# A change to a kernel

A Trainium2 kernel in raw Bass. Each change is traced through the code before it is run; then its result is given, and at the end why.

## The inputs

From the reference program:

~~~python
D_MODEL = 1024
BATCH = 1
SEQ = 512
DEPTH = 2
N_META = 16
BLOCK = 128
A_HEADS = 8
A_HEAD_DIM = 64
IDX_HEADS = 8
IDX_DIM = 64
TOPK_MAX = 256
N_BUCKETS = 32
MAX_DISTANCE = 128
B_HEADS = 4
B_QK_DIM = 128
B_V_DIM = 256
ROPE_BASE = 10000.0
C_HEADS = 16
C_HEAD_DIM = 64
D_FF = 2816
CONV_WIDTH = 3
EPS = 1e-6
A_Q = A_HEADS * A_HEAD_DIM
A_IQ = IDX_HEADS * IDX_DIM
B_QK = B_HEADS * B_QK_DIM
B_V = B_HEADS * B_V_DIM
EVEN_SPLITS = [A_Q, A_Q, A_Q, A_IQ, IDX_DIM, IDX_HEADS, B_QK, B_QK, B_V, B_V]
EVEN_IN = sum(EVEN_SPLITS)
EVEN_OUT = A_Q + B_V
C_W = C_HEADS * C_HEAD_DIM
ODD_IN = 3 * C_W
DEPTH_2 = 1
HEAD_DIM = 64
FOX_HEADS = 4
FOX_W = FOX_HEADS * HEAD_DIM
CONV_W = 256
CONV_K = 3
MLSTM_HEADS = 4
MLSTM_W = MLSTM_HEADS * HEAD_DIM
MLSTM_CHUNK = 64
SWA_Q_HEADS = 8
SWA_KV_HEADS = 2
SWA_W = SWA_Q_HEADS * HEAD_DIM
SWA_KV_W = SWA_KV_HEADS * HEAD_DIM
WINDOW = 128
Q_BLOCK = 128
REL_BUCKETS = 32
REL_MAX_DIST = 128
N_BRANCH = 4
IN_COLS = sum(SPLIT_SIZES)
def setup_inputs(seed=0):
    out = dict(first_inputs(seed))
    for name, value in second_inputs(seed + 1).items():
        if name != "x":
            out[name + "_2"] = value
    return out
def setup_inputs(seed=0):
    import zlib
    import numpy as np
    out = dict(_drawn_inputs(seed))
    spreads = {}
    factors = {'ffn_conv_b': 5.952,
     'fox_q_gain_2': 6.751,
     'fox_k_gain_2': 8.0,
     'mlstm_i_bias_2': 200.0,
     'mlstm_h_gain_2': 3.963,
     'swa_q_gain_2': 8.0,
     'swa_k_gain_2': 8.0,
     'swa_sinks_2': 171.665,
     'rel_bias_2': 2.968}
    for name, (base, spread) in spreads.items():
        noise = np.random.default_rng([zlib.crc32(name.encode()), seed]).standard_normal(out[name].shape)
        drawn = base * np.exp(spread * noise) if base else spread * noise
        out[name] = __import__('jax').numpy.asarray(drawn.astype(out[name].dtype))
    for name, factor in factors.items():
        out[name] = (out[name] * factor).astype(out[name].dtype)
    return out
~~~

## The kernel

This version passes the check below. Parts that the changes do not touch are left out, as marked.

~~~python
from contextlib import ExitStack, contextmanager
import numpy as np
import concourse.bass as bass
from concourse import mybir
F32 = mybir.dt.float32
F32R = mybir.dt.float32r
ALU = mybir.AluOpType
ACT = mybir.ActivationFunctionType
AX_X = mybir.AxisListType.X
P = 128
D = 1024
KB = D // P
META = 16
SEQ = 512
T1 = META + SEQ
# ... lines 16 to 45 left out
        self.sem, self.made, self.read = sem, Count(), {}
    def by(self, ins, k=1):
        ins.then_inc(self.sem, k)
        self.made.step(k)
# ... lines 50 to 53 left out
    def last(self, eng):
        eng.wait_ge(self.sem, self.made.value())
# ... lines 56 to 89 left out
PLAN = make_plan()
UNITS = PLAN["total"]
LOADS = UNITS // LOADS_UNITS
PARAMS = {}
def lay_params():
    at = 0
    for name, cols in (("g_mix0", 8), ("g_ffn0", 8), ("g_mix1", 8), ("g_ffn1", 8), ("g_final", 8), ("g_attn", 8),
                       ("g_ffn2", 8), ("gn", 8), ("conv0", 4 * FB), ("conv1", 4 * FB), ("conv2", 6), ("fq", 1),
                       ("fk", 1), ("sq", 1), ("sk", 1), ("mh", 2), ("rowbias", 1),
                       ("g_both", 8)):
# ... lines 100 to 108 left out
    for name, cols in (("flip", 128), ("cap", 128), ("blockones", 128), ("stickstart", 544), ("rot", 128),
                       ("cos", 528), ("sin", 528), ("decay", 4 * 528), ("selneg", 512), ("onehot1", 384),
                       ("onehot2", 384), ("sele1", 256), ("sele2", 256), ("selu", 4)):
# ... lines 112 to 118 left out
TRI = 1360
def program(nc, xT, w_all, params, consts, extra, sinks, relb1, relb2, scratch, out):
    ctx = ExitStack()
    with ctx:
# ... lines 123 to 128 left out
        ps = ctx.enter_context(nc.psum_tensor("ps", [P, 8, 512], F32))
# ... lines 130 to 148 left out
        raw = sb("raw", [P, 2, KB, 256])
        wh, wl = sb("wh", [P, 4, KB, P], F32R), sb("wl", [P, 4, KB, P], F32R)
# ... lines 151 to 157 stand in the diff
        def param(name, c=0, rows=P):
            a = PARAMS[name][0] + c
            return par[0:rows, a:a + 1]
# ... lines 161 to 164 left out
        class Cut:
            def __init__(self, at=0, arena=arena):
                self.at, self.arena = at, arena
                self.end = 2 * YW if arena is Yf else ARENA
            def __call__(self, words, rows=P, **dims):
                v = self.arena[0:rows, self.at:self.at + words]
# ... lines 171 to 188 left out
        sq_made, sq_used, rms_sum, rms_std = (signal(n) for n in ("sq_made", "sq_used", "rms_sum", "rms_std"))
# ... lines 190 to 193 left out
        sig = {n: signal(n) for n in (
# ... lines 195 to 197 left out
            "idx_dup_read", "p_scores", "p_lo", "p_logits", "p_exp", "p_scaled", "p_turned", "p_copied", "p_av",
            "p_hi", "row_log", "row_scan", "bc_made", "bc_copied", "m_w", "m_wd", "m_s", "m_a", "m_o", "m_ss",
# ... lines 200 to 206 stand in the diff
        block = ctx.enter_context(nc.Block())
        @contextmanager
# ... lines 209 to 219 left out
        def unit(stage, b, i=0):
            u = stage.first + b
            return u % 4, i * stage.advance + (u // 4 + 1)
        def acc(j, T):
            return ps[:, 2 * j:2 * j + 2, 0:T // 2] if T != T2 else ps[:, 2 * j, :]
        def cols(ap, T):
            return ap.rearrange("p (h n) -> p h n", h=2) if T != T2 else ap
# ... lines 227 to 230 left out
        def pe_first(pe, units, T, before=None, both=False):
            js, ns = unit(*units[3])
            xh, xl = normed(T)
            for group in [(k, units[:3]) for k in range(KB)] + [(k, units[3:]) for k in range(KB)]:
                k = group[0]
                if len(group[1]) == 3:
                    h_ready.take(pe, "pe")
                for stage, b in group[1]:
                    j, n = unit(stage, b)
                    if k == 0:
                        pe.wait_ge(split_ready[j], n)
                        if len(group[1]) == 1:
                            rms_std.take(pe, "pe")
                        elif stage.first + b >= 4:
                            pe.wait_ge(acc_free[j], n - 1)
                    for part, (w, x) in enumerate(((wh, xh), (wh, xl), (wl, xh))):
                        for h, (c0, c1) in enumerate(spans(T, b)):
                            mm = pe.matmul(ps[:, 2 * j + h, 0:c1 - c0], w[:, j, k, :], moving(x, k, c0, c1),
# ... lines 249 to 254 stand in the diff
                        pe.wait_ge(cst_landed, 16)
                    else:
                        pe.wait_ge(acc_free[js], ns - 1)
                    norm_pe(pe, T, js, both)
        def three_products(pe, bank, j, k, x, blk, first, last, T=T1):
# ... lines 260 to 264 left out
        def woven_group(pe, u, k, bank, before, x=None, last=KB - 1, T=T1):
            j, n = u % 4, u // 4 + 1
            if k == 0:
                pe.wait_ge(split_ready[j], n)
                pe.wait_ge(acc_free[before % 4], before // 4 + 1)
# ... lines 270 to 272 left out
        def woven_evac(v, u, bank, dst, scale=1.0):
            v.wait_ge(unit_done[u % 4], u // 4 + 1)
            o, src, r = cols(dst, T1), ps[:, bank:bank + 2, 0:264], cols(rs_view(T1), T1)
            if scale == 1.0:
                ins = v.tensor_tensor(o, src, r, ALU.mult)
            else:
                ins = v.scalar_tensor_tensor(out=o, in0=src, scalar=scale, in1=r, op0=ALU.mult, op1=ALU.mult)
# ... lines 280 to 284 left out
        def pe_units(pe, stage, T, src=None, blocks=tuple(range(KB)), groups=None, only=None, start=0, ready=None):
# ... lines 286 to 310 left out
        def evac_units(v, stage, T, dst, scale=1.0, only=None):
# ... lines 312 to 322 left out
        def evac_trip(v, stage, i, dst, n):
            for b in range(n):
                j, k = unit(stage, b, i)
                v.wait_ge(unit_done[j], k)
                v.tensor_tensor(dst[:, b], acc(j, T2), rs_view(T2), ALU.mult).then_inc(acc_free[j], 1)
        def split_hi(act, j, landed):
            act.wait_ge(raw_landed[j // 2], landed)
            act.activation(wh[:, j], raw[:, j // 2, :, P * (j % 2):P * (j % 2) + P], ACT.Copy).then_inc(hi_split, 1)
        def split_after(act, stage, units, i=0):
# ... lines 332 to 338 left out
        def evac_act(act, stage, T, dst, func, only=None):
# ... lines 340 to 348 left out
        def residual_unit(v, stage, T, off, i, b):
# ... lines 350 to 353 left out
            v.tensor_tensor(x, acc(j, T), x, ALU.add).then_inc(acc_free[j], 1)
        YBLK = {T: (lambda part, T=T: part[:, 0:(KB if T == T1 else 10) * T].rearrange("p (b t) -> p b t", t=T))
                for T in (T1, T2)}
        def norm_views(T, both=False):
            cut = Cut()
            sq, total = cut(4 * T, a=4), cut(T)
            return (sq, total) + ((cut(4 * T, a=4), cut(T)) if both else ())
        def first_rs():
            return Yf[:, KB * T1:KB * T1 + T2]
        def rsqrt(act, done, dst, src, bias, scale):
            acts.by(act.activation(dst, src, ACT.Ln, bias=bias, scale=scale))
            acts.last(act)
            done.by(act.activation(dst, dst, ACT.Exp, scale=-0.5))
        def norm_pe(pe, T, j, both):
            views = norm_views(T, both)
# ... lines 369 to 371 left out
            if both:
                mm = pe.matmul(ps[:, 2 * j + 1, :], ones, views[3], start=True, stop=True)
# ... lines 374 to 385 stand in the diff
                    j, n = unit(stage, b % 4, b // 4)
                    act.wait_ge(acc_free[j], n)
                x = X[:, b, off:off + T]
                n_hi.by(act.activation(normed(T)[0][:, b], norm_cols(x, T), ACT.Copy, scale=param(gain, b)))
                if stage is not None:
                    split_hi(act, j, (n + 1) * 16)
                if b >= 4:
                    sq_used.take(act, "act")
                ins = act.activation(views[0][:, b % 4], x, ACT.Square)
                if both:
                    ins = act.activation(views[2][:, b % 4], x, ACT.Square, scale=param("g_final", b))
                sq_made.by(ins)
            sq_used.take(act, "act", 4)
# ... lines 399 to 407 stand in the diff
            else:
                rsqrt(act, rms_std, cols(rs, T), acc(j, T), eps[:, 0:1], 1.0 / D)
            if then is not None:
                act.preload_act_table(then)
        def norm_dve(v, stage, T, off, gain, first, both=False):
            views = norm_views(T, both)
            xh, xl = normed(T)
            for b in range(KB + 1):
                if b < KB and stage is not None:
                    residual_unit(v, stage, T, off, b // 4, b % 4)
                if b:
# ... lines 419 to 424 left out
                    for sq, total in ((views[0], views[1]), (views[2], views[3]))[:1 + both] if both else (views,):
# ... lines 426 to 429 left out
                        if both and total is views[1]:
# ... lines 431 to 434 left out
            rs = rs_view(T)
            if both:
                sig["rs_first"].take(v, "dve")
                dve.by(v.tensor_tensor(rs, ps[:, 2 * j + 1, :], first_rs(), ALU.mult))
                dve.last(v)
                sig["rs_mean"].by(v.tensor_tensor(rs, rs, first_rs(), ALU.mult))
# ... lines 441 to 449 stand in the diff
            return cut(2 * (T + 2), a=2), cut(2 * TU, a=2), cut(2 * TU, a=2), cut(2 * TU, a=2)
        def ffn_act(act, l):
# ... lines 452 to 454 left out
            for c, (m0, n) in enumerate(CHUNKS):
                st = PLAN[f"ffn{l}_up{c}"]
                counts = [(sig["prod_hi"].made, 2), (sig["g_silu"].made, 2)]
                if conv:
                    counts.append((sig["g_conv"].reader("act"), 2))
                with loop(act, n // 2, counts) as i:
# ... lines 461 to 468 left out
                    for mm in range(2):
                        j, k = unit(st, 2 + mm, i)
                        act.wait_ge(acc_free[j], k)
                        sig["prod_hi"].by(act.activation(
                            YBLK[TU](Yh)[:, bass.ds(i * 2 + mm, 1), :].rearrange("p a n -> p (a n)"), t[:, mm],
                            ACT.Copy))
# ... lines 475 to 479 left out
        def ffn_dve(v, l, off):
# ... lines 481 to 484 left out
            rs = rs_view(T)
# ... lines 486 to 534 left out
        def ffn_pe(pe, l):
            T, TU = FFN_T[l]
            pe_first(pe, [(PLAN[f"ffn{l}_up0"], b) for b in range(4)], T)
            for c, (m0, n) in enumerate(CHUNKS):
                pe_units(pe, PLAN[f"ffn{l}_up{c}"], T, start=(c == 0))
                before = y_ready.reader("pe").value()
# ... lines 541 to 573 left out
        def turn_copy(eng, who, jobs, scale=1.0, between=None, base=6, first=0, centred=None):
# ... lines 575 to 611 left out
        def tables_store(act, tb):
            sig["v_made"].take(act, "act")
            act.activation(tb["vec"][0], ps[0:8, 6, 0:384], ACT.Copy)
            sig["v_copied"].by(act.activation(tb["vec"][1], ps[0:8, 7, 0:384], ACT.Copy))
            sig["v_copied"].last(act)
            for which in range(2):
                act.dma_start(scratch[which], tb["vec"][which]).then_inc(v_written, 16)
# ... lines 619 to 623 left out
        def tables_copy(act, dst):
            sig["tb_made"].take(act, "act")
            sig["tb_copied"].by(act.activation(dst, ps[:, 0:4, :].rearrange("p a b -> p (a b)"), ACT.Copy))
# ... lines 627 to 633 left out
        def tables_product(pe, tb):
            pe.wait_ge(b_landed, 80)
            sig["memset_done"].take(pe, "pe")
            for which in range(2):
                mm = pe.matmul(ps[0:8, 6 + which, 0:384], tb["rel"][which], tb["onehot"][which], start=True, stop=True)
            sig["v_made"].by(mm)
# ... lines 640 to 642 left out
                mm = pe.matmul(ps[:, a, :], flip, hank[:, 512 * a:512 * a + 512], start=True, stop=True)
            sig["tb_made"].by(mm)
# ... lines 645 to 657 stand in the diff
                if fill:
                    fill(n, 0)
                if n < N:
                    c = cases[n]
                    if n:
                        pe.wait_ge(sig["p_logits"].sem, done + n)
# ... lines 664 to 667 left out
                    fill(n, 1)
                if 0 <= n - 2 < N:
# ... lines 670 to 680 stand in the diff
                    m, c = n - 1, cases[n - 1]
                    R = c["R"]
                    pe.wait_ge(sig["p_scaled"].sem, done + m + 1)
                    for hh in range(2):
                        for c0, nk, turned, copied, vals in c["tiles"]:
                            mm = flip_over(pe, turned[hh], p["L"][0:R, m % 2, hh, c0:c0 + nk])
                    sig["p_turned"].by(mm)
        def pairs_act(act, cases, p, done=0, fill=None):
            N = len(cases)
            for n in range(N + 2):
                if fill:
                    fill(n, 0)
                if n < N:
                    c, a = cases[n], n % 2
                    R, K = c["R"], c["K"]
                    act.wait_ge(sig["p_logits"].sem, done + n + 1)
                    for hh in range(2):
                        lg = p["L"][0:R, a, hh, 0:K]
                        ins = act.activation(lg, lg, ACT.Exp, bias=p["nm"][0:R, a, hh:hh + 1],
                                             accum_out=p["sm"][0:R, a, hh:hh + 1])
                    if c["sink"] is not None:
                        ins = act.activation(p["es"][:, a], p["es"][:, a], ACT.Exp)
                    sig["p_exp"].by(ins)
                if fill:
                    fill(n, 1)
# ... lines 706 to 712 stand in the diff
                    for dst, src in c["copies"]:
                        ins = act.activation(dst, src, ACT.Copy)
                    sig["p_copied"].by(ins)
        def pairs_dve(v, cases, p, done=0, fill=None, between=None):
            N = len(cases)
            for n in range(N + 2):
                if fill:
                    fill(n, 0)
                if n < N:
                    c, a = cases[n], n % 2
                    R, K = c["R"], c["K"]
                    v.wait_ge(sig["p_scores"].sem, done + n + 1)
                    if n >= 2:
                        v.wait_ge(sig["p_turned"].sem, done + n - 1)
                    for hh in range(2):
                        ins = v.tensor_tensor_reduce(
                            out=p["L"][0:R, a, hh, 0:K], in0=c["src"][hh], in1=c["add"][hh], scale=1.0,
# ... lines 730 to 732 left out
                    if c["sink"] is None:
# ... lines 734 to 742 left out
                if n < N:
                    if between:
                        between(n)
                    v.wait_ge(sig["p_exp"].sem, done + n + 1)
                    if c["sink"] is not None:
                        dve.by(v.tensor_tensor(p["sm"][:, a], p["sm"][:, a], p["es"][:, a], ALU.add))
                        dve.last(v)
                    dve.by(v.reciprocal(p["rc"][0:R, a], p["sm"][0:R, a]))
                    dve.last(v)
                    for hh in range(2):
                        probs = p["L"][0:R, a, hh, 0:K]
                        ins = v.tensor_scalar(probs, probs, p["rc"][0:R, a, hh:hh + 1], None, ALU.mult)
                    sig["p_scaled"].by(ins)
# ... lines 756 to 762 stand in the diff
            iq, ikk = cut(4 * T1, b=4), cut(T1)
            w = Cut()
            rq, rk = w(2 * T1, b=2), w(2 * T1, b=2)
            at = cut.at
            rvT = cut(4 * T1, b=4)
            hank = Cut(at)(2048)
            at = cut.at
            V = cut(5 * 512, t=5)
            w = Cut(at)
            flip = w(128)
            onehot, vec = [w(384, rows=33) for _ in range(2)], [w(384, rows=8) for _ in range(2)]
            relu = Cut(at)(4 * 512, a=2, h=2)
# ... lines 775 to 781 stand in the diff
            split = Cut(cut.at, arena_r)
# ... lines 783 to 789 stand in the diff
                masks.append(A[:, a:a + P * i + META])
            heads = lambda t: t.rearrange("p (h c) -> p h c", h=8)
            return dict(q=YBLK[T1](Yf[:, 0:YW])[:, 4:8], k=YBLK[T1](Yf[:, YW:2 * YW])[:, 4:8], iq=iq, ikk=ikk, rq=rq,
                        rk=rk, rvT=rvT, V=V, relu=relu, masks=masks, p=p, vT=vT, iwT=iwT, cap=cap, TBh=heads(TBh),
                        TBl=heads(TBl), TBhl=(TBh, TBl), ident_r=ident_r, iwt=iwt, m8=m8, PTm=PTm,
                        tables=dict(rel=rel, onehot=onehot, vec=vec, hank=hank, flip=flip))
        def head(a, h, c0, c1):
            return a[64 * (h % 2):64 * (h % 2) + 64, h // 2, c0:c1]
        QTILE = [(0, META)] + [(META + P * i, META + P * i + P) for i in range(4)]
        def dsa_cases(d):
            cases = []
            for i, (q0, q1) in enumerate(QTILE):
                R, K = q1 - q0, P * i + META
                for b in range(4):
                    scores, src, tiles = [], [], []
                    for part in range(4):
                        for hh in range(2):
                            h = 2 * b + hh
                            bank = S_BANK + hh if i < 4 or hh == 0 else F_BANK
                            sc = both(bank) if i == 4 else ps[:, bank, :]
                            ql = head(d["q"], h, q0, q1)
                            one = d["ident_r"][0:R, 0:R]
                            if part == 0:
                                src.append(sc[0:R, 0:K])
                            if part == 0 and i:
                                scores.append((sc[0:R, 0:P * i], ql, head(d["k"], h, META, META + P * i), True))
                            if part == 1:
                                scores.append((sc[0:R, P * i:K], ql, head(d["k"], h, 0, META), i in (0, 4)))
                            for TB in (d["TBh"], d["TBl"]):
                                if part == 2 and i:
                                    w = min(2, i) * P
                                    scores.append((sc[0:R, P * i - w:P * i], one, TB[:, h, 2 * P - w:2 * P], False))
                                if part == 3 and i < 2:
                                    a = (P, P - META)[i]
                                    scores.append((sc[0:R, P * i:K], one, TB[0:R, h, a:a + META], False))
                    for s in range(i):
# ... lines 826 to 836 stand in the diff
                    cases.append(dict(R=R, K=K, scores=scores, src=src, add=[add, add], tiles=tiles, copies=copies,
                                      yh=YBLK[T1](Yh)[:, b, q0:q1], yl=YBLK[T1](Yl)[:, b, q0:q1], sink=None))
# ... lines 839 to 842 left out
        def dsa_v_jobs(d):
            return [([(d["vT"][:, b, q0:q1], P * b) for b in range(4)], [(q1 - q0, (0, 512), d["V"][0:q1 - q0, i])])
# ... lines 845 to 852 left out
        def dsa_pe(pe):
            d = dsa_views()
            pe_first(pe, [(PLAN["a_iq"], b) for b in range(4)], T1, before=sig["v_copied"])
# ... lines 856 to 926 left out
        def dsa_dve(v):
# ... lines 928 to 933 left out
            v.tensor_tensor(cols(d["iwT"], T1), w[64:72], r[64:72], ALU.mult).then_inc(acc_free[j], 1)
            ROUNDS = (KEEP - META) // 8
            def top_k(i, r0, r1):
# ... lines 937 to 946 left out
                if r1 == ROUNDS:
                    dve.by(v.tensor_scalar(rest, rest, TAKEN_LIMIT, NEG, ALU.is_gt, ALU.mult))
                    dve.by(v.memset(d["masks"][i][:, P * i:P * i + META], 0.0))
# ... lines 950 to 954 left out
            for tick in range(TICKS):
# ... lines 956 to 958 left out
                if tick == 10:
                    turn_copy(v, "dve", dsa_turns(d), base=0)
                    sig["idx_dup"].take(v, "dve")
                    sig["idx_dup_read"].by(v.tensor_copy(cols(d["ikk"][64:128], T1), ps[64:128, 2:4, 0:264]))
                    turned_all(v, "dve")
                if tick in INDEX:
# ... lines 965 to 970 stand in the diff
                        if b == 0 and hh == 0:
                            ins = v.tensor_scalar(A, r, w, None, ALU.mult)
# ... lines 973 to 978 left out
                    elif m >= 8:
# ... lines 980 to 1001 left out
        def ret_views():
            cut = Cut()
            q, k = cut(2 * T1, b=2), cut(2 * T1, b=2)
            vT1 = Cut(0)(4 * T1, b=4)
            AT = cut(2 * TRI, b=2)
            vT0 = Cut(5 * T1)(4 * T1, b=4)
            V, G = cut(5 * 512, t=5), cut(4 * T1, b=4)
# ... lines 1009 to 1026 left out
        def ret_fill_pe(pe, u, k, ks):
            before = PLAN["b_g0"].first + 2 if u == PLAN["b_q1"].first else u - 1
# ... lines 1029 to 1096 left out
        def ret_first_pe(pe):
# ... lines 1098 to 1100 left out
            for n in range(4):
                if n == 1:
                    pe.wait_ge(sig["p_lo"].sem, 20)
# ... lines 1104 to 1295 left out
        PAIRS = 8
        STEPS = 3 * PAIRS
# ... lines 1298 to 1308 left out
        CQK = PLAN["c_qk"]
        UB = 2 * unit(CQK, 0)[0]
        Z_BANK = [(UB + 2) % 8, (UB + 4) % 8]
        A_BANK = (UB + 6) % 8
        assert unit(PLAN["c_out"], 0)[0] * 2 == UB
        def stick_views():
            cut = Cut()
            V = cut(5 * 1024, t=5)
# ... lines 1317 to 1322 left out
            AT, AX = cut(2 * 512, h=2), cut(384)
# ... lines 1324 to 1353 left out
        def stick_z(pe, n):
            b, x = n // 3, n % 3
            q, k = stick_qk(b)
            bank = Z_BANK[n % 2]
            if x == 0:
                before, filled = unit(CQK, 2 * b + 1)
                pe.wait_ge(acc_free[before], filled)
# ... lines 1361 to 1366 left out
        def stick_turn(pe, d, m):
            x, bank = m % 3, Z_BANK[m % 2]
            w, a = STEP_WIDTH[x], d["keep"][x]
            pe.wait_ge(sig["a_made"].sem, m + 1)
            if x == 2:
                pe.wait_ge(sig["lead_lo"].sem, m // 3 + 1)
            for at, *cols_ in STEP_EXTRA[x]:
                for hh in range(2):
                    pe.transpose(ps[:, A_BANK, cols_[hh]:cols_[hh] + P], a[:, hh * w + at:hh * w + at + P], ident)
            for slot, at in enumerate(STEP_SLOTS[x]):
                for hh in range(2):
                    mm = pe.transpose(ps[:, bank + hh, P * slot:P * slot + P], a[:, hh * w + at:hh * w + at + P], ident)
            sig["a_turned"].by(mm)
# ... lines 1380 to 1385 stand in the diff
                c0, c1 = (0, LEAD) if t < 0 else (LEAD + P * t, LEAD + P * t + P)
                for i, (s, slot) in enumerate(tiles):
                    for hh in range(2):
                        if slot == "e0":
                            a = d["AX"][:, P * hh:P * hh + P]
                        elif slot == "e1":
                            a = d["AX"][:, 256 + 124 * hh:256 + 124 * hh + LEAD]
                        else:
                            a = d["AT"][:, hh, P * slot:P * slot + P]
                        mm = pe.matmul(o_sums(slice(64 * hh, 64 * hh + 64), c0, c1),
                                       d["V"][:, s, P * b + 64 * hh:P * b + 64 * hh + 64], a,
                                       start=(i == 0), stop=(i == len(tiles) - 1), skip_group_check=True)
            sig["o_used"].by(mm)
        STICK_FILL = [(2, 2), (2, 4), (4, 2)]
        def stick_pe(pe):
# ... lines 1401 to 1407 left out
            turn_pe(pe, v_jobs(d["vT"], d["V"], T1, 8), lambda n: after[n] and stick_group(pe, *after[n]))
# ... lines 1409 to 1440 left out
        def stick_act(act):
# ... lines 1442 to 1446 left out
            turn_copy(act, "act", v_jobs(d["vT"], d["V"], T1, 8),
                      between=lambda n: n == 5 and split_after(act, CQK, (0,)))
            split_after(act, CQK, (1,))
            for n in range(STEPS + 2):
                b, x = n // 3, n % 3
                if n < STEPS:
                    w, bank = STEP_COLS[x], Z_BANK[n % 2]
                    act.wait_ge(sig["z_made"].sem, n + 1)
                    if n >= 2:
                        act.wait_ge(sig["a_turned"].sem, n - 1)
                    for out, sign, at in ((d["keep"], 1.0, 0), (d["rest"], -1.0, 1)):
                        ins = act.activation(by_head(out[x], x, at)[:, :, 0:w], ps[:, bank:bank + 2, 0:w], ACT.Sigmoid,
                                             scale=sign)
                        if x == 1:
                            ins = act.activation(by_head(out[2], 2, at)[:, :, 512:528], ps[:, bank:bank + 2, 400:416],
                                                 ACT.Sigmoid, scale=sign)
                    sig["s_made"].by(ins)
                if 0 <= n - 1 < STEPS:
                    m, bank = n - 1, Z_BANK[(n - 1) % 2]
                    act.wait_ge(sig["a_turned"].sem, m + 1)
# ... lines 1467 to 1475 stand in the diff
                    split_after(act, CQK, (2 * b + 1,))
                if x == 1 and n >= 4:
                    act.wait_ge(sig["o_used"].sem, n - 1)
                    sig["oT_hi"].by(act.activation(rest_cols(Yh, b - 1), o_sums(slice(0, P), LEAD, T3), ACT.Copy))
                if x == 2 and n < STEPS:
                    act.wait_ge(sig["o_used"].sem, n - 1)
                    sig["lead_hi"].by(act.activation(lead_cols(Yh, b), o_sums(slice(0, P), 0, LEAD), ACT.Copy))
# ... lines 1483 to 1488 stand in the diff
            v.memset(d["V"][:, 4], 0.0)
            evac_units(v, PLAN["c_v"], T1, d["vT"][:, :, ::-1], only=range(4, 8))
            turn_copy(v, "dve", v_jobs(d["vT"], d["V"], T1, 8), between=lambda n: n == 4 and stick_evac(v, 0))
# ... lines 1492 to 1498 left out
            for n in range(STEPS + 2):
                b, x = n // 3, n % 3
                if x and b + 1 < PAIRS:
                    stick_evac(v, 2 * (b + 1) + x - 1)
                if n < STEPS:
# ... lines 1504 to 1509 stand in the diff
                if x == 1 and n >= 4:
                    v.wait_ge(sig["oT_hi"].sem, b)
                    sig["oT_lo"].by(v.tensor_tensor(rest_cols(Yl, b - 1), o_sums(slice(0, P), LEAD, T3),
                                                    rest_cols(Yh, b - 1).bitcast(F32), ALU.subtract))
                if x == 2 and n < STEPS:
# ... lines 1515 to 1520 stand in the diff
        WOVEN = PLAN["woven"].first
        WOVEN_GROUPS = [(WOVEN + u, k) for u in range(PLAN["woven"].units) for k in range(KB)]
        def fill_bank(u):
            return F_BANK + (u - WOVEN) % 2
        def fill_pe(pe, u, k):
            before = u - 2 if u >= WOVEN + 2 else max(x for x in range(WOVEN) if x % 4 == F_BANK // 2)
            woven_group(pe, u, k, fill_bank(u), before, T=T2)
# ... lines 1528 to 1530 left out
        def fill_dve(v, u, k):
            if k == KB - 1:
                dst, scale = fill_outs()[u - WOVEN]
                v.wait_ge(unit_done[u % 4], u // 4 + 1)
                src = ps[:, fill_bank(u), :]
                if scale == 1.0:
                    ins = v.tensor_tensor(dst, src, rs_view(T2), ALU.mult)
                else:
                    ins = v.scalar_tensor_tensor(out=dst, in0=src, scalar=scale, in1=rs_view(T2), op0=ALU.mult,
# ... lines 1540 to 1548 left out
        def b2_views():
# ... lines 1550 to 1561 left out
            return dict(
                consts, rows=at(0, T2, rows=68), M=at(512, T2, rows=4), u=at(1024, T2, rows=4),
# ... lines 1564 to 1574 left out
                G=blocks(13312, 13824, 0, 512, 1024, 15360, 14336, 14848),
# ... lines 1576 to 1604 left out
        def fox_cases(d):
            cases = []
            for t in range(4):
                for b in range(2):
# ... lines 1609 to 1615 left out
                    tiles = [(P * s, P, [ps[:, T_BANK + hh, P * s:P * s + P] for hh in range(2)],
# ... lines 1617 to 1619 left out
                    cases.append(dict(
                        R=P, K=K, scores=scores, src=[ps[:, hh, 0:K] for hh in range(2)],
                        add=[d["NC"][:, 2 * b + hh, 0:K] for hh in range(2)], tiles=tiles,
                        copies=[(d["f_PT"][:, :, 0:K], ps[:, T_BANK:T_BANK + 2, 0:K])],
                        yh=YBLK[T2](Yh)[:, b, q0:q0 + P], yl=YBLK[T2](Yl)[:, b, q0:q0 + P], sink=None))
# ... lines 1625 to 1656 left out
        def fox_act(act, fill):
# ... lines 1658 to 1672 left out
            bias = par[64:68, PARAMS["rowbias"][0]:PARAMS["rowbias"][0] + 1]
# ... lines 1674 to 1740 left out
                    sig["mo_den"].by(v.tensor_scalar(d["mo"], d["mo"], CAP, 1.0, ALU.min, ALU.add))
            pairs_dve(v, fox_cases(d), fox_pairs(d), DSA_STEPS, fox_fill(fill), between)
        MP = [(b, s) for b in range(2) for s in range(4)]
        def mlstm_turns(d):
            rows = [(d["u"][:, P * t:P * t + P], 4 * t) for t in range(4)]
# ... lines 1746 to 1769 left out
        def mlstm_pe(pe, fill):
            d = b2_views()
            pe.wait_ge(sig["p_lo"].sem, DSA_STEPS + FOX_STEPS)
# ... lines 1773 to 1797 left out
        def mlstm_w(act, d, n):
# ... lines 1799 to 1802 left out
            for hh in range(2):
                h = 2 * b + hh
                ins = act.activation(d["W"][:, n % 2, hh, 0:T2 - P * s], d["NC"][:, h, P * s:T2], ACT.Exp,
                                     bias=d["ue"][:, 4 * s + h:4 * s + h + 1])
            sig["m_w"].by(ins)
        def mlstm_square(act, d, b):
            act.wait_ge(sig["m_den"].sem, b + 1)
# ... lines 1810 to 1865 left out
        def mlstm_h(v, d, b):
# ... lines 1867 to 1872 left out
            sig["m_den"].by(v.tensor_tensor(d["dn"], den, d["dn"], ALU.max))
            v.wait_ge(sig["m_rd"].sem, b + 1)
            sig["m_h"].by(v.tensor_tensor(d["h"], ps[:, O_AT, :], d["dn"], ALU.mult))
        def mlstm_y(v, d, b):
            v.wait_ge(sig["mo_done"].sem, 1)
# ... lines 1878 to 1908 left out
        def swa_cases(d):
            cases = []
            sink = d["sink"].rearrange("p (a b) -> p b a", a=2)
            for b in range(4):
                for t in range(4):
# ... lines 1914 to 1919 left out
                    tiles = [(P * a, P, [ps[:, T_BANK + hh, P * a:P * a + P] for hh in range(2)],
# ... lines 1921 to 1923 left out
                    cases.append(dict(
                        R=P, K=K, scores=scores, src=[ps[:, hh, 0:K] for hh in range(2)],
                        add=[d["TB"][:, b + 4 * hh, 256 - K:256] for hh in range(2)], tiles=tiles,
                        copies=[(d["s_PT"][:, :, 0:K], ps[:, T_BANK:T_BANK + 2, 0:K])], sink=sink[:, b],
                        yh=YBLK[T2](Yh)[:, 6 + b, q0:q0 + P], yl=YBLK[T2](Yl)[:, 6 + b, q0:q0 + P]))
# ... lines 1929 to 2008 left out
        def merge_pe(pe):
            d = b2_views()
            pe.wait_ge(sig["p_lo"].sem, DSA_STEPS + FOX_STEPS + SWA_STEPS)
# ... lines 2012 to 2014 left out
            before = y_ready.reader("pe").value()
# ... lines 2016 to 2021 left out
            for b, ks in ready + [(b, range(8)) for b in range(4, 8)]:
                for k in ks:
                    if b == 0:
                        pe.wait_ge(y_ready.sem, before + k + 1)
# ... lines 2026 to 2045 left out
        def merge_dve(v):
            d = b2_views()
            t, MG = d["t"], d["MG"]
            for i in range(4):
                if i:
                    st = PLAN[f"gates{i}"]
                    for b in range(8):
                        j, n = unit(st, b)
                        v.wait_ge(unit_done[j], n)
                        v.tensor_tensor(d["G"][b], acc(j, T2), rs_view(T2), ALU.mult).then_inc(acc_free[j], 1)
# ... lines 2056 to 2082 left out
        def _(sp):
# ... lines 2084 to 2103 left out
            sp.dma_start(blocks[:, 0:4], X[:, 0:4, META:META + T2]).then_inc(out_stored, 16)
            for b in range(4):
                j, n = unit(last, b, 1)
                sp.wait_ge(acc_free[j], n)
                sp.dma_start(blocks[:, 4 + b], X[:, 4 + b, META:META + T2]).then_inc(out_stored, 16)
            sp.wait_ge(out_stored, 5 * 16)
        @block.gpsimd
        def _(pool):
            pool.memset(eps[:, 0:1], EPS).then_inc(pool_zero, 1)
            pool.memset(eps[:, 1:2], 64 * EPS).then_inc(pool_zero, 1)
# ... lines 2114 to 2118 left out
            split_lo(0)
            with pool.Fori(1, UNITS // 4) as i:
# ... lines 2121 to 2127 stand in the diff
                ret_pe(pe, g, Fill(lambda u, k, ks: ret_fill_pe(pe, u, k, ks), ret_groups(g)))
            b_out_pe(pe)
# ... lines 2130 to 2137 left out
            ffn_pe(pe, 2)
        @block.scalar
# ... lines 2140 to 2151 stand in the diff
                ret_act(act, g, Fill(lambda u, k, ks: ret_fill_act(act, u, k, ks), ret_groups(g)))
            norm_act(act, PLAN["b_out"], T1, 0, "g_ffn0", (PLAN["ffn0_up0"], 3), ACT.Silu)
            ffn_act(act, 0)
            norm_act(act, PLAN["ffn0_down2"], T1, 0, "g_mix1", (PLAN["c_v"], 3))
            stick_act(act)
            norm_act(act, PLAN["c_out"], T3, META - LEAD, "g_ffn1", (PLAN["ffn1_up0"], 3), ACT.Silu)
            ffn_act(act, 1)
            sig["gain_both"].take(act, "act")
            norm_act(act, PLAN["ffn1_down2"], T2, META, "g_both", (PLAN["f_q"], 1), both=True)
# ... lines 2161 to 2166 left out
            norm_act(act, PLAN["merge_out"], T2, META, "g_ffn2", (PLAN["ffn2_up0"], 3), ACT.Silu)
            ffn_act(act, 2)
        @block.vector
        def _(v):
            tables_dve(v, dsa_views()["tables"])
# ... lines 2172 to 2174 left out
            norm_dve(v, None, T1, 0, "g_mix0", (PLAN["a_iq"], 3))
# ... lines 2176 to 2291 left out
def lay_small(a):
# ... lines 2293 to 2308 left out
    rows = np.zeros((68, 1), np.float32)
# ... lines 2310 to 2332 left out
~~~

## The check

Each version is built for the chip and then run in the instruction-level simulator with its race detector on. The run must end, and the outputs must be finite and agree with the reference within bounds. A version can fail by a data race, a semaphore race, a deadlock, NaN or inf, wrong values, a read of memory that it has not written, or a refusal by the build. The simulator fills memory that was never written with NaN and refuses most reads of bytes that still belong to an earlier tile. The race detector takes semaphore waits and drains, with what follows from them, as order. Queue order serves between TensorE's matmuls and transposes, except in the row-tile case below; on another engine it does not order a compute instruction's write after an earlier compute instruction's read, whatever the distance. It also counts as data races, when nothing orders them, two engines on one PSUM bank and 32-partition quadrant, reads included; two matmuls from different row tiles of one tiling mode into one bank and quadrant; and two Pool instructions in which different Q7 cores both read or both write the same 16 partitions, the cores being counted from each operand's start partition. A wait on an engine's compute instruction covers its earlier compute instructions. Most reads of SBUF or PSUM bytes last written under another tensor's name are refused, padding included.

## Change 1, to the kernel above

~~~diff
--- before.py
+++ after.py
@@ -151,7 +151,7 @@
         par = sb("par", [P, NPARAM])
         cst = sb("cst", [P, NCONST])
         eps = sb("eps", [P, 2])
-        ARENA = 16700
+        ARENA = 17040
         with nc.sbuf_tensor("arena_r", [P, ARENA], F32R) as arena_r:
             pass
         arena = sb("arena", [P, ARENA])
@@ -200,7 +200,8 @@
             "m_std", "mg_sum", "mg_hi", "memset_done", "stage_dve", "o_used", "row_done", "gain_both", "rs_first",
             "rs_mean", "rs_second", "gate_act", "row_bias", "out_gate", "u_made", "u_read", "mo_exp", "m_sq",
             "e_read", "m_h", "m_hi", "m_y", "m_lo", "ret_t", "ret_sum", "ret_sq", "ret_hi", "ret_y", "ret_lo",
-            "mo_den", "mo_done", "m_den", "m_rd", "a_made", "lead_lo", "a_turned", "a_copied", "s_made", "lead_hi")}
+            "mo_den", "mo_done", "m_den", "m_rd", "a_made", "lead_lo", "a_turned", "a_copied", "s_made", "lead_hi",
+            "a_second")}
         turn_done = [signal(f"turn_done{q}") for q in range(2)]
         turn_out = [signal(f"turn_out{q}") for q in range(2)]
         turn_count = {}
@@ -249,6 +250,8 @@
                                            start=(k == 0 and part == 0), stop=(k == KB - 1 and part == 2))
                     if k == KB - 1:
                         mm.then_inc(unit_done[j], 1)
+                if k == 1 and len(group[1]) == 3 and before is not None:
+                    tables_product(pe, dsa_views()["tables"])
                 if k == NORM_AT and len(group[1]) == 3:
                     if before is not None:
                         before.take(pe, "pe")
@@ -374,12 +377,12 @@
             rms_sum.by(mm)
         def norm_act(act, stage, T, off, gain, first, then=None, both=False):
             views = norm_views(T, both)
-            if stage is not None:
-                act.preload_act_table_set("natural_log_exp_and_others")
+            act.preload_act_table_set("natural_log_exp_and_others")
             for b in range(KB):
                 if stage is None and b == 2:
                     for j in (2, 3):
                         split_hi(act, j, 16)
+                    tables_store(act, dsa_views()["tables"])
                 if stage is None:
                     act.wait_ge(x_landed[b // 2], 16)
                 else:
@@ -399,9 +402,7 @@
             j, _ = unit(*first)
             rms_sum.take(act, "act")
             rs = rs_view(T)
-            if stage is None:
-                rms_std.by(act.activation(cols(rs, T), acc(j, T), ACT.Sqrt, bias=eps[:, 0:1], scale=1.0 / D))
-            elif both:
+            if both:
                 rsqrt(act, sig["rs_first"], first_rs(), acc(j, T), eps[:, 0:1], 1.0 / D)
                 sig["rs_mean"].take(act, "act")
                 rsqrt(act, sig["rs_second"], rs, rs, eps[:, 0:1], 1.0 / D)
@@ -441,9 +442,6 @@
                 sig["rs_second"].take(v, "dve")
                 rms_std.by(v.tensor_tensor(rs, rs, first_rs(), ALU.mult))
             rms_std.take(v, "dve")
-            if stage is None:
-                dve.by(v.reciprocal(rs, rs))
-                dve.last(v)
         FFN_T = [(T1, T1), (T3, T2), (T2, T2)]
         def ffn_views(T, TU):
             cut = Cut()
@@ -645,13 +643,15 @@
         S_BANK, F_BANK, T_BANK, O_AT, M_AT_BANK = 0, 4, 2, 6, 7
         def both(bank):
             return ps[:, bank:bank + 2, :].rearrange("p a b -> p (a b)")
-        def pairs_views(cut, tail):
-            L, PT = cut(4 * T1, a=2, h=2), cut(2 * 640, h=2)
+        def pairs_views(cut, tail, width=T1):
+            L, PT = cut(4 * width, a=2, h=2), cut(2 * 640, h=2)
             D, small = tail(4 * P, a=2, h=2), tail(20)
             return dict(L=L, PT=PT, D=D, **pairs_small(small))
         def pairs_small(small):
             views = (small[:, 4 * a:4 * a + 4].rearrange("p (a h) -> p a h", a=2) for a in range(5))
             return dict(zip(("mx", "nm", "sm", "rc", "es"), views))
+        def sums_bank(done, m):
+            return O_AT + m % 2 if done else O_AT
         def pairs_pe(pe, cases, p, done=0, fill=None):
             N = len(cases)
             for n in range(N + 2):
@@ -670,11 +670,12 @@
                     m, c = n - 2, cases[n - 2]
                     R = c["R"]
                     pe.wait_ge(sig["p_copied"].sem, done + m + 1)
-                    if m:
-                        pe.wait_ge(sig["p_lo"].sem, done + m)
+                    banks = 2 if done else 1
+                    if m >= banks:
+                        pe.wait_ge(sig["p_lo"].sem, done + m + 1 - banks)
                     for a, (c0, nk, turned, copied, vals) in enumerate(c["tiles"]):
                         for hh in range(2):
-                            mm = pe.matmul(ps[64 * hh:64 * hh + 64, O_AT, 0:R], vals[hh], copied[hh], start=(a == 0),
+                            mm = pe.matmul(ps[64 * hh:64 * hh + 64, sums_bank(done, m), 0:R], vals[hh], copied[hh], start=(a == 0),
                                            stop=(a == len(c["tiles"]) - 1), skip_group_check=True)
                     sig["p_av"].by(mm)
                 if 0 <= n - 1 < N:
@@ -706,7 +707,7 @@
                 if 0 <= n - 2 < N:
                     m, c = n - 2, cases[n - 2]
                     act.wait_ge(sig["p_av"].sem, done + m + 1)
-                    sig["p_hi"].by(act.activation(c["yh"], ps[:, O_AT, 0:c["R"]], ACT.Copy))
+                    sig["p_hi"].by(act.activation(c["yh"], ps[:, sums_bank(done, m), 0:c["R"]], ACT.Copy))
                 if 0 <= n - 1 < N:
                     m, c = n - 1, cases[n - 1]
                     act.wait_ge(sig["p_turned"].sem, done + m + 1)
@@ -756,7 +757,7 @@
                 if 0 <= n - 2 < N:
                     m, c = n - 2, cases[n - 2]
                     v.wait_ge(sig["p_hi"].sem, done + m + 1)
-                    sig["p_lo"].by(v.tensor_tensor(c["yl"], ps[:, O_AT, 0:c["R"]], c["yh"].bitcast(F32),
+                    sig["p_lo"].by(v.tensor_tensor(c["yl"], ps[:, sums_bank(done, m), 0:c["R"]], c["yh"].bitcast(F32),
                                                    ALU.subtract))
         def dsa_views():
             cut = Cut()
@@ -775,7 +776,7 @@
             A = cut(1344)
             at = cut.at
             tail = Cut(YW + KB * T1, Yf)
-            p = pairs_views(cut, tail)
+            p = pairs_views(cut, tail, 640)
             w = Cut(at)
             vT, iwT = w(4 * T1, b=4), w(T1)[64:72]
             cap = tail(P)
@@ -783,7 +784,7 @@
             TBh, TBl, ident_r = split(2048), split(2048), split(P)
             cut = Cut(split.at)
             iwt, m8, rel = cut(32, t=4), cut(8), [cut(8, rows=33) for _ in range(2)]
-            PTm = cut(2 * P, rows=16, h=2)
+            PTm = cut(2 * P, h=2)
             masks = [None]
             for i in range(1, 5):
                 a = sum(P * x + META for x in range(1, i))
@@ -826,11 +827,12 @@
                         tiles.append((P * s, P, [ps[:, T_BANK + hh, P * s:P * s + R] for hh in range(2)],
                                       [d["p"]["PT"][:, hh, P * s:P * s + R] for hh in range(2)],
                                       [d["V"][:, s + 1, P * b + 64 * hh:P * b + 64 * hh + 64] for hh in range(2)]))
-                    meta = [ps[0:META, M_AT_BANK, P * hh:P * hh + R] for hh in range(2)]
-                    tiles.append((P * i, META, meta, [d["PTm"][:, hh, 0:R] for hh in range(2)],
-                                  [d["V"][0:META, 0, P * b + 64 * hh:P * b + 64 * hh + 64] for hh in range(2)]))
-                    turned = ps[0:META, M_AT_BANK, 0:2 * P].rearrange("p (h c) -> p h c", h=2)
-                    copies = [(d["PTm"][:, :, 0:R], turned[:, :, 0:R])]
+                    rows = P if i else META
+                    meta = [ps[0:rows, M_AT_BANK, P * hh:P * hh + R] for hh in range(2)]
+                    tiles.append((P * i, rows, meta, [d["PTm"][0:rows, hh, 0:R] for hh in range(2)],
+                                  [d["V"][0:rows, 0, P * b + 64 * hh:P * b + 64 * hh + 64] for hh in range(2)]))
+                    turned = ps[0:rows, M_AT_BANK, 0:2 * P].rearrange("p (h c) -> p h c", h=2)
+                    copies = [(d["PTm"][0:rows, :, 0:R], turned[:, :, 0:R])]
                     if i:
                         copies.insert(0, (d["p"]["PT"][:, :, 0:P * i], ps[:, T_BANK:T_BANK + 2, 0:P * i]))
                     add = causal[0:META, 384:384 + META] if i == 0 else d["masks"][i]
@@ -965,6 +967,9 @@
                     m = INDEX[tick]
                     i, b = m // 4 + 1, m % 4
                     A = d["masks"][i][:, 0:P * i]
+                    if m == 15:
+                        v.memset(d["V"][:, 0], 0.0)
+                        v.memset(d["p"]["L"][:, 1, 1, 192:640], 0.0)
                     v.wait_ge(sig["idx_relu"].sem, m + 1)
                     for hh in range(2):
                         r, w = d["relu"][:, m % 2, hh, 0:P * i], d["iwt"][:, i - 1, 2 * b + hh:2 * b + hh + 1]
@@ -1380,6 +1385,7 @@
         def stick_av(pe, d, m):
             b, x = m // 3, m % 3
             pe.wait_ge(sig["a_copied"].sem, m + 1)
+            pe.wait_ge(sig["a_second"].sem, m + 1)
             if x == 0 and b:
                 pe.wait_ge(sig["oT_lo"].sem, b)
             for t, tiles in STEP_AV[x]:
@@ -1467,9 +1473,10 @@
                     if m:
                         act.wait_ge(sig["o_used"].sem, m)
                     e = EXTRA_COLS[m % 3]
+                    ins = act.activation(d["AT"][:, 0], ps[:, bank, :], ACT.Copy)
                     if e:
-                        act.activation(d["AX"][:, 0:e], ps[:, A_BANK, 0:e], ACT.Copy)
-                    sig["a_copied"].by(act.activation(d["AT"], ps[:, bank:bank + 2, :], ACT.Copy))
+                        ins = act.activation(d["AX"][:, 0:e], ps[:, A_BANK, 0:e], ACT.Copy)
+                    sig["a_copied"].by(ins)
                 if x == 1 and b + 1 < PAIRS:
                     split_after(act, CQK, (2 * b + 2,))
                 if x == 0 and 1 <= b < PAIRS:
@@ -1483,6 +1490,11 @@
         def stick_evac(v, u):
             q_k = stick_qk(u // 2)[u % 2]
             woven_evac(v, CQK.first + u, UB, q_k[:, ::-1] if u % 2 else q_k, 1.0 if u % 2 else 64 ** -0.5)
+        def stick_second(v, d, m):
+            v.wait_ge(sig["a_turned"].sem, m + 1)
+            if m:
+                v.wait_ge(sig["o_used"].sem, m)
+            sig["a_second"].by(v.tensor_copy(d["AT"][:, 1], ps[:, Z_BANK[m % 2] + 1, :]))
         def stick_dve(v):
             d = stick_views()
             evac_units(v, PLAN["c_v"], T1, d["vT"][:, :, ::-1], only=range(4))
@@ -1504,6 +1516,8 @@
                     w, keep, rest = STEP_WIDTH[x], d["keep"][x], d["rest"][x]
                     v.wait_ge(sig["s_made"].sem, n + 1)
                     for hh in range(2):
+                        if hh and n:
+                            stick_second(v, d, n - 1)
                         for at, k, first in STEP_SCANS[x]:
                             r = rest[:, hh * w + at:hh * w + at + k]
                             dve.by(v.tensor_tensor_scan(r, r, d["start"][:, first:first + k], 0.0, ALU.mult, ALU.add))
@@ -1515,6 +1529,8 @@
                     v.wait_ge(sig["lead_hi"].sem, b + 1)
                     sig["lead_lo"].by(v.tensor_tensor(lead_cols(Yl, b), o_sums(slice(0, P), 0, LEAD),
                                                       lead_cols(Yh, b).bitcast(F32), ALU.subtract))
+                if n == STEPS:
+                    stick_second(v, d, n - 1)
                 if n < STEPS:
                     dve.last(v)
                     sig["a_made"].by(v.tensor_tensor(keep[:, 0:2 * w], keep[:, 0:2 * w], rest[:, 0:2 * w], ALU.mult))
@@ -2121,7 +2137,6 @@
                 split_lo(i)
         @block.tensor
         def _(pe):
-            tables_product(pe, dsa_views()["tables"])
             dsa_pe(pe)
             ret_first_pe(pe)
             for g in range(2):
@@ -2140,12 +2155,12 @@
         def _(act):
             tables_load(act, dsa_views()["tables"])
             act.wait_ge(pool_zero, 2)
+            act.preload_act_table_set("natural_log_exp_and_others")
             for j in range(2):
                 split_hi(act, j, 16)
-            tables_store(act, dsa_views()["tables"])
             act.wait_ge(par_landed, 16)
+            norm_act(act, None, T1, 0, "g_mix0", (PLAN["a_iq"], 3))
             tables_reload(act, 0, dsa_views()["tables"]["hank"])
-            norm_act(act, None, T1, 0, "g_mix0", (PLAN["a_iq"], 3))
             dsa_act(act)
             ret_first_act(act)
             for g in range(2):
~~~

### Trace

1. The hunks in diff order.
- `ARENA` goes from 16700 to 17040 words, and signal `a_second` is new.
- `pe_first` calls `tables_product` (banks 6, 7) after k == 1.
- `norm_act` always preloads the ln/exp set and stores the tables at b == 2. The Sqrt branch goes, and so does the DVE `reciprocal`.
- `pairs_views` gets `width`. `sums_bank` alternates banks 6 and 7 when `done` is nonzero, in the PE, ACT and DVE halves.
- In DSA, L is 640 wide, PTm has 128 rows and the meta tile spans 128 rows for i ≥ 1. At m == 15 two memsets hit V[:,0] and L[:,1,1,192:640].
- In stick, AT[:,0] stays with ACT and AT[:,1] moves to DVE, with an `a_second` wait in `stick_av`.
- The start of the PE and ACT programs is reordered.

2. Arena sum for `dsa_views`, in words. iq and ikk end at 2640, rvT at 4752, V at 7312, A at 8656. L (4·640) ends at 11216, PT at 12496, TBh at 14544, TBl at 16592, ident_r at 16720. Then iwt ends at 16752, m8 at 16760, rel at 16776, PTm at 17032. 17032 ≤ 17040 closes it. The growth is 1360 bytes per partition; the other allocations are left out, so no total can be formed.

3. Does the start deadlock? ACT does b = 0 and b = 1, then at b == 2 issues `split_hi` for j = 2, 3 and waits in `tables_store` for `v_made`. PE needs `split_ready` for units 0 to 2 and `h_ready` for k = 0, 1, then runs `tables_product`. The split for j = 2 stands before the store. `h_ready` for k = 1 should rest on the second `n_hi`; the DVE lines are partly left out, but the printed `if b:` handling trails by one block, so it needs nothing of ACT's b = 2. PE reaches k = 2 only after `v_made`, so no cycle shows.

4. Are banks 6 and 7 free there? Units 0 to 2 use banks 0 to 5, and unit 3 is the second group. `before.take(pe, "pe")` with `v_copied` stands before `norm_pe` at j = 3, so ACT's reads of banks 6 and 7 end first. `b_landed` and `memset_done` are still waited on inside `tables_product`. Nothing printed between the old place and the new one reads rel or onehot. The squares and sums occupy words 0 to 2640, clear of hank at 2640 and vec above 4752.

5. First norm: `rsqrt` does Ln with bias eps and scale 1/D, waits through `acts.last`, then Exp with scale −0.5. That is 1/sqrt(mean + eps), the value that Sqrt and `reciprocal` gave. `rms_std` still gets one increment and `rms_std.take(v, "dve")` stays, so DVE readers are ordered. The Trainium skill's page on ScalarE tables names `natural_log_exp_and_others` as holding both functions, so no wrong table is read.

6. Wider meta tile: can uninitialised data enter? For i = 1, PE transposes L columns 128 to 256, while only 0 to 144 are written by the softmax. L starts at 8656, where vT (2112 words, all partitions) ends at 10768. L[1,1] starts at 8656 + 1920 = 10576, so its column 192 is word 10768, exactly where vT stops. The memset covers 10768 to 11216, the end of L. All stale columns are thus finite, written under `arena`. The largest read, i = 4, is columns 512 to 640, inside the width.

7. Do the stale columns alter values? They meet V slot 0 rows 16 to 127, set to zero by `v.memset(d["V"][:, 0], 0.0)`; the V job for i = 0 writes only rows 0 to 16. Finite times zero adds nothing. PTm[0:128,:,0:R] is copied before each read. For i = 0, `rows` is META and nothing widens.

8. Does the V memset race with relu? V[:,0] is words 4752 to 5264, which is relu[0,0], last used at m = 14, hh = 0. ACT's write of it was waited on through `idx_relu` ≥ 15. The hh = 0 DVE read precedes the hh = 1 accumulation into A, which must wait for A; that wait is in the omitted lines 973 to 978. Slot a = 1, in use at m = 15, is not touched. The copy of V job 0 must follow the memset. V slots 2 and 3 overlap relu's a = 1, so a wait for the end of m = 15 is natural, but its line is left out.

9. Does the L memset hit iwT, rows 64:72 at words 10768 to 11296? iwT is read by PE's turn, whose result ACT copies at tick 10, where DVE waits for it in `turned_all(v, "dve")`, and iwt is read from m = 0 on. DVE has therefore observed that PE read before m = 15. vT itself is untouched. PE sees both memsets through `p_scaled`.

10. Alternating sums. At m = 2 PE waits for `p_lo` ≥ done + 1, case 0's completion, before writing bank 6 again; at m = 3, done + 2. That is the right case for two banks, and DSA keeps m ≥ 1 with done + m. PT stays single: ACT copies case n−1 only after `p_av` for n−2. Fills use banks 4 and 5, scores 0 and 1, turns 2 and 3. The meta use of bank 7 belongs to DSA, where `done` is 0. `mlstm_pe` and `merge_pe` wait for the full `p_lo` count. Whether an omitted Fox or SWA line touches bank 7 is not printed.

11. Stick, DVE half. `stick_second` for m = n−1 sits before the hh = 1 scans: n = 1 handles 0, n = 12 handles 11, n = 23 handles 22, and `n == STEPS` handles 23. That is 24 increments, and `stick_av` waits for m + 1. DVE waits for `a_turned` ≥ m + 1 before reading and `o_used` ≥ m before overwriting AT[:,1], so av(m−1) has finished.

12. Can those waits form a cycle? At DVE tick n they need turn(n−1) and av(n−2). The turn needs `a_made` ≥ n, and av needs `a_second` ≥ n−1, both from DVE tick n−1. `lead_lo` for an x == 2 turn and `oT_lo` for x == 0 also come from earlier DVE ticks. No cycle.

13. PSUM in stick: ACT reads `bank`, DVE reads `bank + 1`; the sigmoid of n uses the other pair. The open point is `stick_z(n)`, which rewrites both banks of Z_BANK[n%2] after the copies of n−2. Before, `a_copied` covered both. If av(n−2) precedes z(n) in PE's order, its new wait covers DVE's read; if z(n) comes first with only an `a_copied` wait, bank + 1 races. Lines 1361 to 1366 and the order in `stick_pe` are left out, so this stays open.

14. ACT's extra copy: `a_copied` now rides on AX when e is nonzero, after the AT[:,0] copy on the same engine, and a wait on it covers the earlier copy.

15. Weighing: no printed line yields a fault. The riskiest new access is PE's read of stale L columns against V's padding rows; the memset starting at word 10768 and the zeroed V slot close it. The remaining risk is the unseen order of `stick_z` against DVE's bank read, then bank 7 in Fox and SWA. The forecast is a pass.

Verdict before the run: it passes the check (chance of passing: 77 in 100).

### Result

The version passed the check.

## Why change 1 passed

A near version produced NaN or inf:

~~~text
NonfiniteError: ps has 7680 nan elements, 23.4375%
~~~

From that version to this one:

~~~diff
--- before.py
+++ after.py
@@ -970,4 +970,5 @@
                     if m == 15:
                         v.memset(d["V"][:, 0], 0.0)
+                        v.memset(d["p"]["L"][:, 1, 1, 192:640], 0.0)
                     v.wait_ge(sig["idx_relu"].sem, m + 1)
                     for hh in range(2):
~~~

The change widens the meta tile to `rows = P if i else META`, so for i = 1 the transpose takes columns 128 to 256 of `L`, though K = 144 and the softmax writes only 0 to 144. The rest must be finite: it meets rows of `V` slot 0 that `v.memset(d["V"][:, 0], 0.0)` cleared, and NaN times zero is still NaN.

Most of it is finite because `vT` was laid over the same words, 8656 to 10768. `L[:,1,1]` starts at 10576, so only from its column 192 on is the tile outside `vT`. `v.memset(d["p"]["L"][:, 1, 1, 192:640], 0.0)` covers words 10768 to 11216, the end of `L`.

The near version lacks that line, and its message fits: columns 192 to 256 are 64, and of 128 partitions eight were written through `w(T1)[64:72]` (`iwT`), leaving 120. 64 × 120 = 7680. The percentage gives 32768 elements, which is 128 × 256, the size of the meta block in `ps` that ACT copies to `PTm`. The read is therefore likely that copy, for i = 1 with the second `L` slot. The rule that unwritten memory holds NaN comes from the check; no run shows what a chip would hold there.

The trace in hindsight. The forecast was right. Steps 6 and 7 decided it: `vT` ends at word 10768, the memset starts there, and zeroed `V` rows cancel finite leftovers. The near version's 7680 confirms that boundary. 

Step 8 (order of the `V` memset after the `relu` read and before the `V` copy), step 10 (bank 7 in Fox and SWA) and step 13 (`stick_z` against DVE's read of `bank + 1`) rested on left-out lines. The pass settles them for the simulator only, without showing which lines order them. Step 3 inferred from `if b:` that DVE trails by a block; the pass shows no deadlock.

To carry over. When a partial tile is widened to full rows against zeroed values, check each stale column of the other operand for a finite earlier write, slot by slot and partition by partition, because zero does not cancel NaN.
